# A change to a kernel

A Trainium2 kernel in raw Bass for eight cores. Each change is traced through the code before it is run; then its result is given, and at the end why.

## The inputs

From the reference program:

~~~python
D_MODEL = 1024
BATCH = 8
SEQ = 2048
DEPTH = 1
DEC_BATCH = 128
DEC_SEQ = 8
PAST_LEN = 16384
PAGE_SIZE = 128
D_A = D_MODEL
D_B = D_MODEL
K_A = 3
K_B = 31
PLE_DIM = 256
EPS = 1e-6
LN_EPS = 1e-5
SPLITS = [D_A, 2 * D_A, 3 * D_A, 4 * D_A,
          4 * D_A + D_B, 4 * D_A + 2 * D_B, 4 * D_A + 3 * D_B,
          4 * D_A + 3 * D_B + D_MODEL]
D_IN = 4 * D_A + 3 * D_B + 2 * D_MODEL
kernel_name = "hybrid_shortconv_conformer_conv_decoder_step"
def setup_inputs(seed: int = 0) -> dict:
    key = jax.random.key(seed)
    ks = jax.random.split(key, 24)
    f32 = jnp.float32
    def nrm(k, shape, scale):
        return jax.random.normal(k, shape, f32) * scale
    return {
        "x_prompt": nrm(ks[0], (BATCH, SEQ, D_MODEL), 1.0),
        "x_sample": nrm(ks[1], (DEC_BATCH, DEC_SEQ, D_MODEL), 1.0),
        "state_conv_a": nrm(ks[2], (DEPTH, DEC_BATCH, K_A - 1, D_A), 1.0),
        "state_conv_b": nrm(ks[3], (DEPTH, DEC_BATCH, K_B - 1, D_B), 0.5),
        "p_prompt": nrm(ks[4], (DEPTH, BATCH, SEQ, PLE_DIM), 1.0),
        "p_sample": nrm(ks[5], (DEPTH, DEC_BATCH, DEC_SEQ, PLE_DIM), 1.0),
        "g_mix": 1.0 + nrm(ks[6], (DEPTH, D_MODEL), 0.02),
        "w_in": nrm(ks[7], (DEPTH, D_MODEL, D_IN), D_MODEL ** -0.5),
        "w_conv_a": nrm(ks[8], (DEPTH, K_A, D_A), K_A ** -0.5),
        "w_out_a": nrm(ks[9], (DEPTH, D_A, D_MODEL), D_A ** -0.5),
        "w_conv_b": nrm(ks[10], (DEPTH, K_B, D_B), K_B ** -0.5),
        "b_conv_b": nrm(ks[11], (DEPTH, D_B), 0.02),
        "ln_g": 1.0 + nrm(ks[12], (DEPTH, D_B), 0.02),
        "ln_b": nrm(ks[13], (DEPTH, D_B), 0.02),
        "w_out_b": nrm(ks[14], (DEPTH, D_B, D_MODEL), D_B ** -0.5),
        "w_o": nrm(ks[15], (DEPTH, D_MODEL, D_MODEL), D_MODEL ** -0.5),
        "w_pe": nrm(ks[16], (DEPTH, PLE_DIM, D_MODEL), PLE_DIM ** -0.5),
        "g_ple": 1.0 + nrm(ks[17], (DEPTH, D_MODEL), 0.02),
        "w_pg": nrm(ks[18], (DEPTH, D_MODEL, D_MODEL), D_MODEL ** -0.5),
        "g_final": 1.0 + nrm(ks[19], (D_MODEL,), 0.02),
    }
~~~

## The kernel

This version passes the check below. Parts that the changes do not touch are left out, as marked.

~~~python
import contextlib
import numpy as np
import concourse.bass as bass
import concourse.mybir as mybir
from concourse.bass_utils import run_bass_kernel_spmd
F32 = mybir.dt.float32
BF16 = mybir.dt.bfloat16
AF = mybir.ActivationFunctionType
ALU = mybir.AluOpType
D = 1024
NCH = 8
EPS = 1e-6
LN_EPS = 1e-5
NTOK = 2176
NTB = 1152
V_GMIX, V_GPLE, V_BCONV, V_LNG, V_LNB = 0, 8, 16, 24, 32
V_WCA = 40
NV = 64
BLOCKS = [
    dict(row0=0, t0=0, wb=288, pb=256),
    dict(row0=1152, t0=512, wb=512, pb=512),
]
NP = 512
# ... lines 24 to 35 stand in the diff
NTA = 5
BORDER = [7, 0, 1, 2, 3, 4, 5, 6]
# ... lines 38 to 48 left out
class Block:
    def __init__(self, bi):
        blk = BLOCKS[bi]
        self.bi, self.row0, self.wb, self.pb = bi, blk["row0"], blk["wb"], blk["pb"]
        self.sw = self.wb - self.pb
        self.U = NP // self.pb
        self.uw = 2 * self.wb
        self.n = self.U * self.wb
        self.N = 2 * self.n
        self.last = bi == len(BLOCKS) - 1
# ... lines 59 to 62 left out
    def pcols(self, a):
        return a[:, :, 0:self.pb]
    def scols(self, a):
        return a[:, :, self.pb:self.wb]
# ... lines 67 to 82 left out
class Queue:
    def __init__(self, e, sems, tally, done):
        self.e, self.sems, self.tally, self.done, self.seen = e, sems, tally, done, {}
    def wait_ge(self, *steps):
        for step in steps:
            if step is not None:
                sem, n = self.tally.value(step)
                if self.seen.get(sem, 0) < n:
                    self.seen[sem] = n
                    self.e.wait_ge(self.sems[sem], n)
    def inc(self, *steps):
        self.tally.mark(self.done, 1, steps)
        return self.sems[self.done], 1
    def landed(self, sem, *steps):
        self.tally.mark(sem, 16, steps)
        return self.sems[sem], 16
# ... lines 99 to 111 left out
class Steps:
    def __init__(self, q, tally):
        self.q, self.tally, self.left, self.used = q, tally, {}, []
    def nothing(self, *a, **k):
        pass
# ... lines 117 to 123 stand in the diff
    out_proj = out_res = out_turn = emb = emb_act = emb_act_half = emb_add = final_scale = last_add = last_scale = state_out = nothing
def walk(v):
    left, weights = v.left, v.tally.weights
# ... lines 127 to 129 left out
    def new(what):
# ... lines 131 to 137 left out
    def emptied(un, *steps):
        left["ps", un[1]] = left["ps", un[1] + 1] = steps
# ... lines 140 to 146 left out
    def wuse(nm, j, c0=0):
# ... lines 148 to 187 left out
    def stat(src, after, half=False, sink=None):
# ... lines 189 to 201 left out
    def do_block(B):
        bi, U, nt, last = B.bi, B.U, B.nt, B.last
        nxt = [] if last else blocks[bi + 1].tiles
        count["tmp"] = count["wdif"] = 0
        ntmp = TW // B.uw
        def talloc():
            return new("tmp") % ntmp
        def tleft(t, *steps):
            left["tmp", t] = steps
        def product8(un, t, u, sis=(0, 1), src="u"):
            for si in sis:
                v.product(B, un, t, src, u, si)
        def proj(t, u, src="u"):
# ... lines 215 to 217 left out
        def halves(t, src, u, un):
            for si in range(2):
                for q in range(2):
# ... lines 221 to 227 stand in the diff
        def mm(un):
            return "mm", un[0], 1
# ... lines 230 to 241 left out
        def glu(j, u, bv, bg):
# ... lines 243 to 247 left out
            emptied(bg, ("glu.t", B.bi, j, u))
        def conv(j):
            t = wuse("cv", j), wuse("cw", j)
            parts = [palloc()] + ([palloc()] if B.sw else [])
# ... lines 252 to 263 stand in the diff
            if j == 0:
                v.square_sum(B, j, p, None)
# ... lines 266 to 274 left out
        def layer_stats():
# ... lines 276 to 344 left out
        def weight_sums(c0, ja, jb):
            ca, cb = c0 if type(c0) is tuple else (c0, c0)
            ta, tb = wuse("in", ja, ca), wuse("in", jb, cb)
            i = new("wdif") % 2
            d = ("wx" if ca != cb else "wd", i)
            v.weight_sums(B, (c0, ja), ta, tb, d)
            gw[c0, ja] = ta, tb, d
        def seven(key, keep, evac, fill, mid, order=(1, 0)):
            ta, tb, d = gw.pop(key)
# ... lines 354 to 386 left out
        def seven_gates(c0, ja, jb, fill, mid):
            ga, gb = tget(c0 == 8 or ja == 7), tget(c0 == 8 or jb == 7)
            key = c0, ja
# ... lines 390 to 399 left out
        def glu_late(j):
            t = wuse("in", j, 5)
            bg = proj(t, 0)
            wfree(t, mm(bg))
            glu(j, 0, held2[j], bg)
# ... lines 405 to 412 stand in the diff
            bh, bc = proj(th, 0), proj(tc, 0)
            short_s(j, 0, bh, bc)
# ... lines 415 to 429 left out
            def mid(end):
# ... lines 431 to 447 left out
        def z_part(j, u):
# ... lines 449 to 453 left out
            hv = halves(t, "u", u, un)
# ... lines 455 to 472 left out
        tg, tah, ready = {}, {}, {}
# ... lines 474 to 722 left out
            short_chunk(1)
        for j in range(2, NCH):
# ... lines 725 to 734 stand in the diff
            if j < 5:
                v.half_sums(B, (0, 1, 3)[j - 2])
        flush(pend_taps)
        if bi:
            lru = [0, 2, 1, 3]
        else:
            flush(pend_sums)
            conv(6)
            c = count["pair"]
            lru = [pairs[(c + i) % 4] for i in range(4)]
# ... lines 745 to 755 stand in the diff
            tmp_to_pool(left, B, i)
        if not bi:
            pg = pool.pop([i for i, t in enumerate(pool) if not t[2]][-1])
# ... lines 759 to 763 left out
        assert U == 1 or 0 in o0
        use_pairs(*o0)
# ... lines 766 to 771 stand in the diff
        use_pairs(1)
        touch(1)
        layer_stats()
        weight_sums(7, 4, 5)
# ... lines 776 to 844 left out
        got = out_proj(1)
# ... lines 846 to 875 left out
    for B in blocks:
        do_block(B)
def tmp_to_pool(left, B, i):
    key = "own", (i // 2 if B.U == 2 else i)
    left[key] = left.get(key, ()) + left.get(("tmp", i), ())
def emit(nc, tally):
    def din(name, shape):
        return nc.dram_tensor(name, shape, F32, kind="ExternalInput").ap()
    def dout(name, shape):
        return nc.dram_tensor(name, shape, F32, kind="ExternalOutput").ap()
# ... lines 886 to 892 stand in the diff
    w_cv = din("w_cv", [NCH, 128, D])
    w_cw = din("w_cw", [NCH, 128, D])
    w_o = din("w_o", [D, D])
    w_pg = din("w_pg", [D, D])
    w_pe = din("w_pe", [256, D])
    vecs_d = din("vecs", [128, NV])
    gfin_d = din("gfin", [128, D])
    gmix_d = din("gmix", [128, D])
    y_d = dout("y", [NTOK, D])
# ... lines 902 to 912 stand in the diff
        idb = sb("idb", [128, 128], BF16)
        onesf = sb("onesf", [128, 32], F32)
        vecs = sb("vecs", [128, NV], F32)
        gfin = sb("gfin", [128, D], F32)
        mhalf = sb("mhalf", [128, 1], F32)
        epsb = sb("epsb", [128, 1], F32)
        hista = sb("hista", [128, NCH, 32], F32)
        halo_s = sb("halo_s", [128, NCH, 2], F32)
        uT = sb("uT", [128, NCH, NTB], BF16)
        yaT = sb("yaT", [128, NCH, NTB], BF16)
# ... lines 923 to 929 stand in the diff
        wpg_t = regb[:, 2 * D + 2 * NTB:(NCH + 2) * D + 2 * NTB].rearrange("p (k m) -> p k m", m=D)
        wpe_t = regb[:, 0:2 * D].rearrange("p (k m) -> p k m", m=D)
        pT = regb[:, 2 * D:2 * D + 2 * NTB].rearrange("p (q t) -> p q t", t=NTB)
# ... lines 933 to 943 stand in the diff
        xs = [xsa[:, D * i:D * i + D] for i in range(NXS)]
        xsh = [t.rearrange("p (h m) -> p h m", h=2) for t in xs]
        x0 = [xsh[i] if i < NXS else AB[i - NXS] if i < NXS + 4 else xsh[0] for i in range(9)]
        mis = sb("mis", [128, SEXT0 + 16 * (1 + NPOS)], BF16)
# ... lines 948 to 954 left out
        pgo = [t[:, 12 * HMAX:12 * HMAX + D] for t in (xsb, mis)]
# ... lines 956 to 958 left out
        tmp = sb("tmp", [128, TW], F32)
# ... lines 960 to 963 left out
        vkeeps = [sb(f"vkeep{i}", [128, 2, 64], F32)[:] for i in range(3)]
        skeep = sb("skeep", [128, NCH, 34], F32)
        ps = st.enter_context(nc.psum_tensor("ps", [128, 8, 512], F32))
        psb = ps.bitcast(BF16)
        sem = {nm: st.enter_context(nc.semaphore(nm)) for nm in SEMAPHORES}
        def pp(B, un):
            return ps[:, un[1]:un[1] + 2, 0:B.wb]
        def tmp_at(B, t):
            return tmp[:, B.uw * t:B.uw * t + B.uw]
# ... lines 973 to 984 left out
        def vcol(off, j=0):
            return vecs[:, off + j:off + j + 1]
# ... lines 987 to 990 left out
        def shifted(rows, w, step, n):
            return bass.AP(tensor=rows.tensor, offset=rows.offset, ap=[[NG * w, 32], [step, 4], [1, n]])
# ... lines 993 to 1016 left out
        class Tensor(Steps):
# ... lines 1018 to 1028 left out
            def product(self, B, un, t, src, u, si, part=None):
                q, b = self.q, un[1] + si
                ks = range(NCH) if part is None else range(4 * part, 4 * part + 4)
                c0 = B.uw * u + B.wb * si
# ... lines 1033 to 1036 left out
                if src == "u":
                    q.wait_ge(*[("uT", B.bi, i) for i in range(c0 // 128, (c0 + B.wb + 127) // 128)])
# ... lines 1039 to 1045 left out
            def conv(self, B, j, t, parts):
                q, bi, w_ = self.q, B.bi, [ring[i % NRING] for i in t]
                q.wait_ge(("w", t[0]), ("w", t[1]), ("R", bi, j))
                for i, un in enumerate(parts):
# ... lines 1050 to 1061 stand in the diff
                                                start=(st == 0), stop=(st == 1),
                                                tile_position=(0, 32 * cg), skip_group_check=True)
                    mm.then_inc(*q.inc(("cvr", bi, j, i), *([("cv", bi, j)] if i == len(parts) - 1 else [])))
            def layer_stats(self, B, un, lt):
                q, w = self.q, B.N // 4
                for i, (src, nm) in enumerate(((accs, "accs"), (accq, "accq"))):
                    q.wait_ge("onesf", (nm, B.bi, 7, 0), (nm, B.bi, 7, 1), *self.left.get(("ps", un[1] + i), ()))
# ... lines 1069 to 1073 left out
            def seven(self, B, at, p, b, wsrc, usrc, s, first):
                q, bi, wb = self.q, B.bi, B.wb
                c0 = wb * s
# ... lines 1077 to 1084 left out
                if usrc[0] == "u":
                    k0, c0 = usrc[1], c0 + B.n * usrc[2]
# ... lines 1087 to 1144 left out
        class Scalar(Steps):
            def begin(self):
                q = self.q
                q.e.dma_start(out=vecs[:], in_=vecs_d).then_inc(*q.landed("vecs", "vecs"))
                q.wait_ge("mhalf")
                q.e.activation(out=ssq[:, 63:64], in_=mhalf[:], func=AF.Square)
            def stat(self, k, src, after, half, sink):
                q = self.q
                of = {"x0": x0, "xs": xsh, "A": Abuf, "B": Bbuf}[src[0]][src[1]]
                to = junk if sink is None else xn[sink]
# ... lines 1155 to 1157 left out
                q.e.activation(out=h2(to), in_=of, func=AF.Square, accum_out=ssq[:, k:k + 1]).then_inc(*q.inc(("sq", k)))
            def scale_x0(self, i, k, act):
                q = self.q
                if act:
                    q.wait_ge(("x0", i), ("rsd", k), ("turned", i - 4))
                    q.e.activation(out=h2(xo[i % 4]), in_=x0[i], func=AF.Copy, scale=rsd[:, k:k + 1]) \
                        .then_inc(*q.inc(("xo", i)))
            def glu(self, B, j, u, bv, bg, t):
                q = self.q
# ... lines 1167 to 1193 stand in the diff
                if j == 0:
                    q.wait_ge(*self.left.get("accq", ()))
                    q.e.activation(out=accq[:, r0:r0 + B.n], in_=cbuf[:, j, r0:r0 + B.n], func=AF.Square) \
                        .then_inc(*q.inc(("accq", B.bi, 0, p)))
                    return
                to = tmp_at(B, t) if type(t) is int else tile(B, t)
                q.wait_ge(*self.left.get(("tmp", t) if type(t) is int else t[0:2], ()))
                q.e.activation(out=to[:, 0:B.n], in_=cbuf[:, j, r0:r0 + B.n], func=AF.Square) \
                    .then_inc(*q.inc(("cc", B.bi, j, p)))
            def layer_stats(self, B, un, lt):
                q, w, bi = self.q, B.N // 4, B.bi
                t = tile(B, lt)
                tm, tv, ts = t[:, 0:w], t[:, w:2 * w], t[:, 2 * w:4 * w]
                q.wait_ge(("ls", bi, 0), *self.left.get(lt[0:2], ()))
                q.e.activation(out=tm, in_=ps[:, un[1], 0:w], func=AF.Copy, scale=-1.0 / D).then_inc(*q.inc(("ln.m", bi)))
# ... lines 1209 to 1211 left out
                q.e.activation(out=tv, in_=tv, func=AF.Ln, bias=epsb[:, 0:1]).then_inc(*q.inc(("ln.l", bi)))
# ... lines 1213 to 1294 left out
            def last_add(self, B, ti, be, c):
                q = self.q
                for h in range(2):
                    q.wait_ge(("E", B.bi, ti, h), *self.left.get("junk", ()))
                    q.e.activation(out=junk[:, 512 * h:512 * h + 512], in_=Bbuf[ti % 2][:, h], func=AF.Square,
                                   scale=1.0 / 32, accum_out=ssq[:, c + h:c + h + 1]).then_inc(*q.inc(("sq", c + h)))
# ... lines 1301 to 1306 left out
        class Vector(Steps):
# ... lines 1308 to 1324 left out
            def turn(self, i, b):
                q = self.q
                q.wait_ge("vecs", ("turned", i))
                q.e.tensor_tensor(out=uT[:, :, 128 * i:128 * i + 128],
                                  in0=psb[:, b, :].rearrange("p (k t) -> p k t", t=128),
                                  in1=vecs[:, V_GMIX:V_GMIX + 8].unsqueeze(2).to_broadcast([128, NCH, 128]),
                                  op=ALU.mult).then_inc(*q.inc(("uT", 0, i)))
            def glu(self, B, j, u, bv, bg, t):
                q, gj, v = self.q, 8 * B.bi + j, j % 2
                tg, pv, keep = B.two(tmp_at(B, t)), pp(B, bv), vkeeps[j % 3]
                q.wait_ge(("mm", bv[0], 1), ("glu.t", B.bi, j, u))
# ... lines 1336 to 1344 stand in the diff
                                               op0=ALU.add, op1=ALU.mult)
# ... lines 1346 to 1354 stand in the diff
                if B.last:
                    one = q.e.scalar_tensor_tensor(
# ... lines 1357 to 1378 stand in the diff
                if j == 0:
                    return
                tq = (tmp_at(B, t) if type(t) is int else tile(B, t))[:, 0:B.n]
# ... lines 1382 to 1384 left out
                q.e.tensor_tensor(out=accs[:, cols], in0=cbuf[:, 0, cols] if j == 1 else accs[:, cols],
                                  in1=cbuf[:, j, cols], op=ALU.add).then_inc(*q.inc(("accs", bi, j, p)))
# ... lines 1387 to 1389 left out
            def layer_stats(self, B, un, lt):
# ... lines 1391 to 1393 left out
                q.e.scalar_tensor_tensor(out=tv, in0=ps[:, un[1] + 1, 0:w], scalar=1.0 / D, in1=tv,
                                         op0=ALU.mult, op1=ALU.subtract).then_inc(*q.inc(("ln.d", B.bi)))
            def short_s(self, B, j, u, bh, bc, t):
# ... lines 1397 to 1401 left out
                one = q.e.tensor_tensor(out=B.rows(sext[:, :, 1:1 + NPOS], u), in0=B.split(pc), in1=B.split(th), op=ALU.mult)
                if B.sw:
                    one = q.e.tensor_tensor(out=sexts[:, 32 + 64 * u:96 + 64 * u].rearrange("p (s n) -> p s n", s=2),
                                            in0=B.scols(pc), in1=B.scols(th), op=ALU.mult)
                one.then_inc(*q.inc(("s", B.bi, j, u)))
            def short_taps(self, B, j, u, t, has0):
# ... lines 1408 to 1413 left out
                parts = [[(k, p0, out(t2), src) for k, p0, out, src in taps(B, j, u)]]
# ... lines 1415 to 1417 left out
                for i, ops in enumerate(parts):
                    before = None
                    for k, p0, o, src in ops:
# ... lines 1421 to 1425 left out
                        one = q.e.tensor_scalar(out=o, in0=src, scalar1=wt[0], scalar2=None, op0=ALU.mult) if k == 0 else \
                            q.e.scalar_tensor_tensor(out=o, in0=src, scalar=wt[k], in1=o, op0=ALU.mult, op1=ALU.add)
                        one.then_inc(*q.inc((*name, i, k, p0), *([(*name, i, 2)] if (k, p0) == ops[-1][0:2] else [])))
            def short_gate(self, B, j, u, t, z):
                q = self.q
                q.wait_ge(("tp", B.bi, j, u, 1 if B.sw else 0, 2), ("z", B.bi, j, u), *self.left.get("yaT", ()))
                q.e.tensor_tensor(out=B.rng(yaT[:, j], u).rearrange("p (s n) -> p s n", s=2), in0=B.two(tmp_at(B, t)),
                                  in1=B.two(tmp_at(B, z)), op=ALU.mult).then_inc(*q.inc(("ya", B.bi, j, u)))
            def branch_z(self, B, j, u, bz, bb, t):
                q, tz = self.q, B.two(tmp_at(B, t))
                q.wait_ge(("mm", bb[0], 1), ("zs", B.bi, j, u))
                q.e.tensor_tensor(out=tz, in0=pp(B, bb), in1=tz, op=ALU.mult).then_inc(*q.inc(("z", B.bi, j, u)))
# ... lines 1438 to 1446 left out
            def weight_sums(self, B, key, ta, tb, d):
                q = self.q
                name = "gw", B.bi, *key
                d0, d1, d2 = dif[d[0]][d[1]]
# ... lines 1451 to 1457 stand in the diff
                q.e.tensor_tensor(out=W[:, 0:512], in0=W[:, 512:D], in1=W[:, 0:512], op=ALU.subtract) \
                    .then_inc(*q.inc((*name, 2)))
                q.wait_ge((*name, 1))
                q.e.tensor_tensor(out=d2, in0=A[:, 512:D], in1=d1, op=ALU.subtract).then_inc(*q.inc((*name, 3)))
            def seven_plus(self, B, at, n, to, b, kp):
                q, wb = self.q, B.wb
# ... lines 1464 to 1467 left out
            def seven_mul(self, B, at, h, tz, tv, src, step):
# ... lines 1469 to 1471 left out
                q.e.tensor_tensor(out=a, in0=tmp_at(B, tv)[:, 0:B.n] if src is None else ps[:, src, 0:B.wb], in1=a,
                                  op=ALU.mult).then_inc(*q.inc(("ev", *at, 1, h), *([("z", B.bi, at[2], 0)] if h else [])))
            def norm(self, B, j, u):
                q, c = self.q, B.rng(cbuf[:, j], u)
                q.wait_ge(("c", B.bi, j), ("ln", B.bi, u, 0))
                q.e.tensor_tensor(out=c, in0=c, in1=B.rng(accs, u), op=ALU.mult).then_inc(*q.inc(("n0", B.bi, j, u)))
# ... lines 1478 to 1550 left out
        class Pool(Steps):
# ... lines 1552 to 1556 left out
            def load_weight(self, t, key):
                q, k = self.q, t % NRING
                nm, c0, j = key
                src = w_in[c0 * NCH + j, :, :] if nm == "in" else {"oa": w_oa, "ob": w_ob, "cv": w_cv, "cw": w_cw}[nm][j, :, :]
                q.wait_ge(*self.left.get(("ring", k), ()))
                q.e.dma_start(out=ring[k][:, :], in_=src).then_inc(*q.landed(f"ring{k}", ("w", t)))
            def stat(self, k, src, after, half, sink):
                q, f = self.q, 4.0 if half else 1.0
                q.wait_ge(("sq", k))
                q.e.tensor_scalar(out=msq[:, k:k + 1], in0=ssq[:, k:k + 1], scalar1=f / D, scalar2=f * EPS,
                                  op0=ALU.mult, op1=ALU.add).then_inc(*q.inc(("msq", k)))
                q.wait_ge("mhalf", ("msq", k))
                q.e.tensor_tensor(out=rsd[:, k:k + 1], in0=msq[:, k:k + 1], in1=mhalf[:, 0:1], op=ALU.pow) \
# ... lines 1570 to 1588 stand in the diff
                q.wait_ge(("ln.m", B.bi), ("ln.r", B.bi))
                q.e.tensor_tensor(out=t[:, 3 * w:4 * w], in0=t[:, 0:w], in1=t[:, 2 * w:3 * w], op=ALU.mult) \
                    .then_inc(*q.inc(("ln.x", B.bi)))
            def short_in(self, B, j):
                q = self.q
                q.wait_ge(("keep", 0, j) if B.bi else "halo", *self.left.get("sext", ()))
                one = q.e.tensor_copy(out=sext[:, 6:8, 0:1], in_=halo_s[:, j, :].unsqueeze(2))
                if B.sw:
                    q.wait_ge("hista")
                    one = q.e.tensor_copy(out=sexts[:, 0:32], in_=hista[:, j, :])
                one.then_inc(*q.inc(("sx", B.bi, j)))
            def short_keep(self, B, j):
                q = self.q
                sk = skeep[:, j, :].rearrange("p (s w) -> p s w", s=2)
                to = sk[:, :, 0:1] if B.last else halo_s[:, j, :].unsqueeze(2)
                q.wait_ge(("s", B.bi, j, B.U - 1), ("sx", B.bi, j))
                one = q.e.tensor_copy(out=to, in_=sext[:, 6:8, NPOS:NPOS + 1])
                if B.sw:
                    one = q.e.tensor_copy(out=sk[:, :, 1:17], in_=sexts[:, 128:160].rearrange("p (s w) -> p s w", s=2))
                one.then_inc(*q.inc(("keep", B.bi, j)))
            def last_weight(self, B, nm, k):
                q = self.q
                to, src = {"wo": (wo_t, w_o), "wpe": (wpe_t, w_pe)}[nm]
# ... lines 1612 to 1632 left out
        class Sync(Steps):
            def x0_in(self, i):
                q = self.q
                sem_ = f"x0_{i}" if i < NXS + 4 else "xs0"
                q.e.dma_start(out=x0[i], in_=h2(x_d[128 * i:128 * i + 128, :])).then_inc(*q.landed(sem_, ("x0", i)))
            def begin(self):
# ... lines 1639 to 1642 left out
                q.e.dma_start(out=hista[:], in_=sa_d).then_inc(*q.landed("hista", "hista"))
# ... lines 1644 to 1646 left out
            def load_x(self, u, slot, row):
                q = self.q
                q.wait_ge(*self.left.get(("xs", slot), ()))
# ... lines 1650 to 1678 stand in the diff
                q.wait_ge(("ln.x", bi))
                q.e.dma_start(out=lnd[bi].rearrange("q (g w) -> g q w", g=4),
                              in_=tile(B, lt)[0:128:32, 2 * w:4 * w].rearrange("p (q w) -> p q w", q=2)) \
                    .then_inc(*q.landed("lnw", ("lnw", bi)))
                q.wait_ge(("lnw", bi))
                for u in range(B.U):
                    for i, dst in enumerate((accs, accq)):
                        q.e.dma_start(out=B.rng(dst, u),
                                      in_=lnd[bi][i:i + 1, B.uw * u:B.uw * u + B.uw].to_broadcast([128, B.uw])) \
                            .then_inc(*q.landed(f"ln{i}{u}", ("ln", bi, u, i)))
            def gate_weight_in(self, k):
# ... lines 1690 to 1694 left out
                q.e.dma_start(out=gate_in(PG, k), in_=w_pg[128 * k:128 * k + 128, :]) \
                    .then_inc(*q.landed(f"pgs{k % 2}", ("pgs", k)))
# ... lines 1697 to 1706 left out
            def load_gfin(self):
                q = self.q
                q.wait_ge(("pgm", 6))
                q.e.dma_start(out=gfin[:], in_=gfin_d).then_inc(*q.landed("gfin", "gfin"))
            def load_gmix(self, B, gm):
                q = self.q
                q.wait_ge(*self.left.get(gm[0:2], ()))
                q.e.dma_start(out=tile(B, gm)[:, 0:D], in_=gmix_d).then_inc(*q.landed("gmix", "gmix"))
            def transpose_next(self, B, what, ti, to):
                q, i = self.q, ti % 2
                if what == "uT":
                    q.wait_ge(("xn", ti))
                    q.e.dma_start_transpose(out=uT[:, :, 128 * ti:128 * ti + 128], in_=xn[i]) \
                        .then_inc(*q.landed(f"tr{i}", ("uT", 1, ti)))
                else:
                    q.wait_ge(("xb", B.bi, ti, 1), *self.left.get(("u2", i), ()))
                    q.e.dma_start_transpose(out=u2Ts[i][:], in_=xb[i]).then_inc(*q.landed(f"u2{i}", ("u2T", B.bi, ti)))
            def final_scale(self, B, ti, k):
                q, row0 = self.q, B.tiles[ti]
                q.wait_ge(("D", B.bi, ti))
                q.e.dma_start(out=h2(y_d[row0:row0 + 128, :]), in_=Bbuf[ti % 2]) \
# ... lines 1728 to 1734 stand in the diff
                q.e.dma_start(out=sk_d, in_=skeep[:]).then_inc(*q.landed("sk", "sk"))
            def last_scale(self, B, ti, c):
                q, row0 = self.q, B.tiles[ti]
                q.wait_ge(("lg", 0))
                q.e.dma_start(out=y_d[row0:row0 + 128, 0:512], in_=Bbuf[ti % 2][:, 0]).then_inc(*q.landed("yl0", ("yl", 0)))
            def end(self):
                n0, n1 = ntiles
                self.q.wait_ge(("yl", 0), ("yl", 1), "sk", "hist", *[("ko", 8 + j) for j in range(5, 8)],
# ... lines 1743 to 1757 left out
        def _(e):
            sp = Sync(Queue(e, sem, tally, "sp_done"), tally)
            walk(sp)
            sp.end()
# ... lines 1762 to 1768 stand in the diff
           g_mix, w_in, w_conv_a, w_out_a, w_conv_b, b_conv_b, ln_g, ln_b,
           w_out_b, w_o, w_pe, g_ple, w_pg, g_final):
    f = lambda a: np.ascontiguousarray(np.asarray(a, dtype=np.float32))
# ... lines 1772 to 1787 left out
    for st, sh, pi, po in np.ndindex(2, 4, 8, 8):
# ... lines 1789 to 1799 left out
    gord = (128 * np.arange(8)[:, None] + np.arange(128).reshape(NG, 4).T.reshape(1, 128)).reshape(D)
# ... lines 1801 to 1803 left out
    ginv = np.argsort(gord)
# ... lines 1805 to 1809 left out
    for c in range(NC):
# ... lines 1811 to 1814 left out
        m["x"] = np.concatenate([x_prompt[c], xs_], axis=0)[rows]
        m["pT"] = np.ascontiguousarray(np.concatenate([p_prompt[0, c], ps_], axis=0)[rows].T).reshape(2, 128, NTOK)
        sa = state_conv_a[0, s0:s0 + 16]
# ... lines 1818 to 1824 stand in the diff
    res = run_bass_kernel_spmd(_CACHE["nc"], in_maps, core_ids=list(range(NC)))
    R = res.results
    yo = [R[c]["y"][inv] for c in range(NC)]
# ... lines 1828 to 1830 left out
    def sk(c):
        return R[c]["sk"].transpose(1, 0, 2).reshape(D, 2, 17)
    nca_p = np.stack([sk(c)[:, :, 0].T for c in range(NC)], axis=0)[None]
# ... lines 1834 to 1840 stand in the diff
    out = (y_prompt, y_sample, nca_p, ncb_p, nca_s, ncb_s)
    return tuple(np.ascontiguousarray(o, dtype=np.float32) for o in out)
~~~

## The check

Each version is built for the chip and then run in the instruction-level simulator with its race detector on. The run must end, and the outputs must be finite and agree with the reference within bounds. A version can fail by a data race, a semaphore race, a deadlock, NaN or inf, wrong values, a read of memory that it has not written, or a refusal by the build. The simulator fills memory that was never written with NaN and refuses most reads of bytes that still belong to an earlier tile.

## Change 1, to the kernel above

~~~diff
--- before.py
+++ after.py
@@ -24,12 +24,11 @@
 NPOS = 128
 HV = 4
 WP = HV + NPOS
-WS = 5 * 16
 NG = 32
 NRING = 14
 NXS = 4
 TW = 6 * D
-RP, RS = NG * WP, NG * WS
+RP, RS = NG * WP, 2 * NG * 16
 SEXT0 = 6 * D
 HMAX = NTB // 2
 XT0 = 2 * HMAX
@@ -117,7 +116,7 @@
     begin = identity = load_x0 = fill = stat = scale_x0 = turn = load_weight = load_x = sample_hist = nothing
     last_weight = gate_weight_in = gate_weight_scale = gate_weight_load = nothing
     scale_next = transpose_next = load_gmix = load_gfin = load_p = carry_state = drain = nothing
-    product = glu = glu_out = conv = conv_out = square_sum = layer_stats = layer_spread = nothing
+    product = glu = glu_out = conv = conv_out = conv_bias = square_sum = layer_stats = layer_spread = nothing
     short_in = short_s = short_tap0 = short_taps = short_gate = short_keep = branch_z = nothing
     half_sums = weight_sums = seven = seven_copy = seven_plus = seven_gate = seven_silu = seven_mul = nothing
     norm = norm_silu = silu_z = yb_mul = gate_tanh = merge = merge_sum = nothing
@@ -221,7 +220,7 @@
                     v.product(B, un, t, src, u, si, q)
                     if (si, q) != (1, 1):
                         yield
-        pend_taps, pend_sums, pend_fin = [], [], []
+        pend_taps, pend_sums, pend_fin, pend_bias = [], [], [], []
         def flush(work):
             while work:
                 work.pop(0)()
@@ -252,12 +251,17 @@
             v.conv(B, j, t, parts)
             for ti in t:
                 wfree(ti, ("cv", bi, j))
-            ts = talloc() if B.sw else None
-            v.conv_out(B, j, parts, ts)
+            ts, tm = talloc() if B.sw else None, []
+            while j == NCH - 1 and len(tm) < U:
+                tm = [t for t in tm if t != ntmp - 1] + [talloc()]
+            v.conv_out(B, j, parts, tm, ts)
             for i, un in enumerate(parts):
-                emptied(un, ("ca", bi, j, i))
+                emptied(un, ("ta", bi, j, i))
+            for t in tm:
+                tleft(t, ("tb", bi, j, 0))
             if B.sw:
-                tleft(ts, ("tb", bi, j, 1))
+                tleft(ts, ("c", bi, j))
+            pend_bias.append(lambda: v.conv_bias(B, j, ts))
             for p in range(2):
                 pend_sums.append(lambda *a, p=p: square_sum(j, p, *a))
         def square_sum(j, p, take=None):
@@ -405,8 +409,8 @@
             v.glu_out(B, j)
         def short_pair(j, filler):
             flush(pend_taps)
+            weight_sums((3, 0), j, j)
             flush(pend_sums)
-            weight_sums((3, 0), j, j)
             v.short_in(B, j)
             use_pairs(1 if j > 1 else 0, 3)
             th, tc = wuse("in", j, 2), wuse("in", j, 1)
@@ -725,10 +729,12 @@
             if bi:
                 use_pairs(0)
                 glu_late(j)
+                flush(pend_bias)
                 short_pair(j, value(j + 1) if j < NCH - 1 else gate_gen(0))
                 continue
             conv(j - 2)
             glu_proj(j)
+            flush(pend_bias)
             short_chunk(j)
             if j + 1 < NCH:
                 v.sample_hist(j + 1)
@@ -745,11 +751,14 @@
         use_pairs(*lru)
         if not bi:
             gate_plain(0)
-        flush(pend_sums)
+            flush(pend_bias)
+            flush(pend_sums)
         gate_plain(1)
+        flush(pend_bias)
         if not bi:
             v.half_sums(B, 2)
         weight_sums(7, 2, 3)
+        flush(pend_sums)
         use_pairs(*(lru[0:2] if U == 2 else lru[2:3]))
         conv(7)
         for i in range(ntmp):
@@ -766,6 +775,7 @@
         touch(*o0)
         queue(("a", 0))
         rest()
+        flush(pend_bias)
         mids = [lambda f=f: f(tget) for f in pend_sums]
         pend_sums.clear()
         gates("a", 7, 2, 3, ("a", 1), mids=mids)
@@ -886,7 +896,7 @@
     x_d = din("x", [NTOK, D])
     pT_d = din("pT", [2, 128, NTOK])
     sa_d = din("sa", [128, NCH, 32])
-    sb_d = din("sb", [D, 512])
+    sb_d = din("sb", [NCH, 128, RS])
     w_in = din("w_in", [9 * NCH, 128, D])
     w_oa = din("w_oa", [NCH, 128, D])
     w_ob = din("w_ob", [NCH, 128, D])
@@ -902,11 +912,11 @@
     vk_d = dout("vk", [D, 2, 16])
     vs_d = dout("vs", [D, 2, 64])
     sk_d = dout("sk", [128, NCH, 34])
-    hist_d = dout("hist", [D, 512])
+    hist_d = dout("hist", [D, RS // 2])
     vd = [nc.dram_tensor(f"vd{i}", [NCH, 8, 128, WP], BF16).ap() for i in range(2)]
     lnd = [nc.dram_tensor(f"lnd{i}", [2, Block(i).N], F32).ap() for i in range(2)]
     wpgd = nc.dram_tensor("wpgd", [NCH, 128, D], BF16).ap()
-    vsd = nc.dram_tensor("vsd", [NCH, 8, 128, WS], BF16).ap()
+    vsd = nc.dram_tensor("vsd", [NCH, 128, RS], BF16).ap()
     with contextlib.ExitStack() as st:
         def sb(name, shape, dt):
             return st.enter_context(nc.sbuf_tensor("t_" + name, shape, dt))
@@ -923,7 +933,7 @@
         cbuf = sb("cbuf", [128, NCH, NTB], F32)
         cbufb = cbuf.bitcast(BF16)
         ring = [sb(f"ring{i}", [128, D], BF16) for i in range(NRING)]
-        reg = sb("reg", [128, RP + RS], F32)
+        reg = sb("reg", [128, ((NCH + 2) * D + 2 * NTB) // 2], F32)
         regb = reg.bitcast(BF16)
         R = [regb[:, RP * i:RP * (i + 1)] for i in range(2)]
         Rs = [regb[:, 2 * RP + RS * i:2 * RP + RS * (i + 1)] for i in range(2)]
@@ -933,11 +943,11 @@
         wo_t = cbufb[:, :, NTB:NTB + D]
         AB = [cbuf[:, 2 * i:2 * i + 2, 0:512] for i in range(4)]
         Abuf, Bbuf = AB[0:2], AB[2:4]
-        vta = sb("vt", [128, 2 * 8 * (WP + WS)], BF16)
+        vta = sb("vt", [128, 2 * 1536], BF16)
         vtf = [vta[:, 8 * WP * i:8 * WP * (i + 1)].rearrange("p (s w) -> p s w", s=8) for i in range(2)]
         vt = [t[:, :, HV:WP] for t in vtf]
-        vts = [vta[:, 16 * WP + 8 * WS * i:16 * WP + 8 * WS * (i + 1)] for i in range(2)]
-        vth, vtn = [[t[:, a:b].rearrange("p (s w) -> p s w", s=8) for t in vts] for a, b in ((0, 512), (512, 640))]
+        vtn = [vta[:, 16 * WP + 128 * i:16 * WP + 128 * (i + 1)] for i in range(2)]
+        halo_v = sb("halo_v", [128, NCH, 8, HV], BF16)
         sexts = sb("sexts", [128, 160], F32)[:]
         xsa = sb("xs", [128, NXS * D], F32)
         xsb = xsa.bitcast(BF16)
@@ -1050,12 +1060,12 @@
                     if i:
                         q.wait_ge(("Rs", bi, j))
                     q.wait_ge(*self.left.get(("ps", un[1]), ()), *self.left.get(("ps", un[1] + 1), ()))
-                    src, wr, first, n = ((R[j % 2], WP, HV, NPOS), (Rs[j % 2], WS, 16, 16))[i]
+                    src, n = ((R[j % 2], NPOS), (Rs[j % 2], 16))[i]
                     for k in range(8):
                         for st in range(2):
                             for cg in range(4):
                                 g = 8 * cg + k
-                                c0 = wr * g + (0, first)[i] + (0 if i else first) - st * (16 if i else 1)
+                                c0 = RS // 2 * st + 16 * g if i else WP * g + HV - st
                                 o = ps[32 * cg:32 * cg + 32, un[1], 32 * k:32 * k + n] if i else \
                                     ps[32 * cg:32 * cg + 32, un[1] + k // 4, n * (k % 4):n * (k % 4) + n]
                                 mm = q.e.matmul(o, lhsT=w_[st][:, 32 * g:32 * g + 32], rhs=src[:, c0:c0 + n],
@@ -1167,27 +1177,18 @@
                 q.wait_ge(("mm", bg[0], 1), *self.left.get(("tmp", t), ()))
                 q.e.activation(out=B.two(tmp_at(B, t)), in_=pp(B, bg), func=AF.Tanh, scale=0.5) \
                     .then_inc(*q.inc(("glu.t", B.bi, j, u)))
-            def conv_out(self, B, j, parts, ts):
-                q = self.q
-                for i, un in enumerate(parts):
-                    q.wait_ge(("tb", B.bi, j, i))
-                    c = cbuf[:, j, 0:B.N].rearrange("p (s n) -> p s n", s=2 * B.U)
-                    end = [("c", B.bi, j)] if i == len(parts) - 1 else []
-                    if i == 0:
-                        for u in range(2):
-                            src = ps[:, un[1]:un[1] + 2, :].rearrange("p b (x a l) -> p a (b x) l", a=8, l=32)
-                            to = c[:, B.U * u:B.U * u + B.U, 0:B.pb].rearrange("p s (a x l) -> p s a x l", x=4, l=32)
-                            for h in range(B.U):
-                                na = 4 // B.U
-                                a0 = 4 * u + na * h
-                                q.e.activation(out=to[:, h], in_=src[:, a0:a0 + na], func=AF.Identity, scale=0.5,
-                                               bias=vcol(V_BCONV, j)) \
-                                    .then_inc(*q.inc(*([("ca", B.bi, j, 0), *end] if (u, h) == (1, B.U - 1) else [])))
-                    else:
-                        src = ps[:, un[1], 0:256].rearrange("p (s a l) -> p s a l", s=4, l=32)[:, :, :, 0:16]
-                        to = c[:, :, B.pb:B.wb].rearrange("p s (a l) -> p s a l", l=16)
-                        q.e.activation(out=to, in_=src, func=AF.Identity, scale=0.5, bias=vcol(V_BCONV, j)) \
-                            .then_inc(*q.inc(("ca", B.bi, j, 1), *end))
+            def conv_bias(self, B, j, ts):
+                q = self.q
+                c = cbuf[:, j, 0:B.N].rearrange("p (s n) -> p s n", s=2 * B.U)
+                q.wait_ge(("tb", B.bi, j, 0))
+                q.e.activation(out=B.pcols(c), in_=B.pcols(c), func=AF.Identity, scale=0.5, bias=vcol(V_BCONV, j)) \
+                    .then_inc(*q.inc(*([] if B.sw else [("c", B.bi, j)])))
+                if B.sw:
+                    q.wait_ge(("tb", B.bi, j, 1))
+                    src = tmp_at(B, ts)[:, 256:512].rearrange("p (s a l) -> p s a l", s=4, l=32)[:, :, :, 0:16]
+                    to = B.scols(c).rearrange("p s (a l) -> p s a l", l=16)
+                    q.e.activation(out=to, in_=src, func=AF.Identity, scale=1.0, bias=vcol(V_BCONV, j)) \
+                        .then_inc(*q.inc(("c", B.bi, j)))
             def square_sum(self, B, j, p, t):
                 q, r0 = self.q, B.n * p
                 q.wait_ge(("c", B.bi, j))
@@ -1336,9 +1337,7 @@
                 if gj >= 2:
                     q.wait_ge(("vd", gj - 2))
                     if gj - 2 < NCH:
-                        q.wait_ge(("vdh", gj - 2))
-                    if B.sw:
-                        q.wait_ge(("vsd", gj - 2))
+                        q.wait_ge(("vh", gj - 2))
                 if B.bi:
                     q.wait_ge(*self.left.get(("wd", j % 2), ()))
                 one = q.e.scalar_tensor_tensor(out=B.rows(vt[v], u), in0=B.split(tg), scalar=1.0, in1=B.split(pv),
@@ -1346,9 +1345,6 @@
                 if gj >= 3:
                     q.wait_ge(("ko", gj - (3 if j >= 3 else (2, 2, 5)[j])))
                 if B.sw:
-                    q.e.scalar_tensor_tensor(
-                        out=vts[v][:, 512 + 64 * u:576 + 64 * u].rearrange("p (s n) -> p s n", s=2), in0=B.scols(tg), scalar=1.0,
-                        in1=B.scols(pv), op0=ALU.add, op1=ALU.mult)
                     one = q.e.scalar_tensor_tensor(
                         out=keep[:, u, :].rearrange("p (s n) -> p s n", s=2), in0=B.scols(tg), scalar=1.0,
                         in1=B.scols(pv), op0=ALU.add, op1=ALU.mult)
@@ -1357,22 +1353,32 @@
                         out=keep[:, :, 0:16].rearrange("p s (a n) -> p s a n", n=4), in0=B.split(tg)[:, :, :, NPOS - 4:],
                         scalar=1.0, in1=B.split(pv)[:, :, :, NPOS - 4:], op0=ALU.add, op1=ALU.mult)
                 one.then_inc(*q.inc(("glu", B.bi, j, u)))
-            def conv_out(self, B, j, parts, ts):
+            def conv_out(self, B, j, parts, tm, ts):
                 q, bi = self.q, B.bi
-                sides = []
-                for i, un in enumerate(parts):
-                    if i == 0:
-                        got, mid = ps[:, un[1]:un[1] + 2, :], cbuf[:, j, 0:1024]
-                        q.wait_ge(("cvr", bi, j, 0), *self.left.get(("c", j), ()))
+                mid = [tmp[:, B.uw * tm[0]:B.uw * tm[0] + 1024] if tm else cbuf[:, j + 1, 0:1024]]
+                q.wait_ge(("cvr", bi, j, 0), *self.left.get(("c", j), ()))
+                for key in [("tmp", t) for t in tm] or [("c", j + 1)]:
+                    q.wait_ge(*self.left.get(key, ()))
+                q.e.transpose(out=mid[0], in_=ps[:, parts[0][1]:parts[0][1] + 2, :]).then_inc(*q.inc(("ta", bi, j, 0)))
+                if B.sw:
+                    mid.append(tmp_at(B, ts)[:, 0:256])
+                    q.wait_ge(("cvr", bi, j, 1), *self.left.get(("tmp", ts), ()))
+                    q.e.transpose(out=mid[1], in_=ps[:, parts[1][1], 0:256]).then_inc(*q.inc(("ta", bi, j, 1)))
+                c = B.pcols(cbuf[:, j, 0:B.N].rearrange("p (s n) -> p s n", s=2 * B.U))
+                q.wait_ge(("ta", bi, j, 0))
+                for a in range(B.U):
+                    if B.U == 2:
+                        src = mid[0].rearrange("p (k x s a c) -> p a (x s) k c", k=8, x=4, a=2, c=4)[:, a]
+                        to = c[:, :, NPOS * a:NPOS * a + NPOS].rearrange("p s (x l) -> p x s l", x=4)
                     else:
-                        got, mid = ps[:, un[1], 0:256], tmp_at(B, ts)[:, 0:256]
-                        q.wait_ge(("cvr", bi, j, 1), *self.left.get(("tmp", ts), ()))
-                    sides.append((got, mid))
-                    q.e.transpose(out=mid, in_=got).then_inc(*q.inc(("ta", bi, j, i)))
-                for i, (got, mid) in enumerate(sides):
-                    q.wait_ge(("ta", bi, j, i))
-                    q.e.transpose(out=got, in_=mid.rearrange("p (k x c) -> p x k c", k=8, c=4)) \
-                        .then_inc(*q.inc(("tb", bi, j, i)))
+                        src = mid[0].rearrange("p (k x c) -> p x k c", k=8, c=4)
+                        to = cbuf[:, j, 0:B.N].rearrange("p (h x l) -> p x h l", x=4, l=32)
+                    one = q.e.transpose(out=to, in_=src)
+                one.then_inc(*q.inc(("tb", bi, j, 0)))
+                if B.sw:
+                    q.wait_ge(("ta", bi, j, 1))
+                    q.e.transpose(out=tmp_at(B, ts)[:, 256:512], in_=mid[1].rearrange("p (k x c) -> p x k c", k=8, c=4)) \
+                        .then_inc(*q.inc(("tb", bi, j, 1)))
             def square_sum(self, B, j, p, t):
                 q, bi = self.q, B.bi
                 cols = slice(B.n * p, B.n * p + B.n)
@@ -1451,7 +1457,7 @@
                 A, W = ring[ta % NRING], ring[tb % NRING]
                 q.wait_ge(("w", ta), ("w", tb), *self.left.get(d, ()))
                 if d[0] == "wd":
-                    q.wait_ge(*[("vd", 8 * B.bi + i) for i in (6, 7)], *[("vdh", i) for i in (6, 7) if not B.bi])
+                    q.wait_ge(*[("vd", 8 * B.bi + i) for i in (6, 7)], *[(nm, i) for nm in ("vh", "vsd") for i in (6, 7) if not B.bi])
                 q.e.tensor_tensor(out=d0, in0=W[:, 0:512], in1=A[:, 0:512], op=ALU.subtract).then_inc(*q.inc((*name, 0)))
                 q.wait_ge((*name, 0))
                 q.e.tensor_tensor(out=d1, in0=W[:, 512:D], in1=d0, op=ALU.subtract).then_inc(*q.inc((*name, 1)))
@@ -1570,19 +1576,22 @@
                     .then_inc(*q.inc(("rsd", k)))
             def sample_hist(self, j):
                 q = self.q
-                if j >= 2:
-                    q.wait_ge(("vsd", j - 2))
-                q.e.dma_start(out=vts[j % 2][:, 0:512], in_=sb_d[128 * j:128 * j + 128, :]) \
-                    .then_inc(*q.landed(f"vts{j % 2}", ("vtsh", j)))
+                q.e.dma_start(out=vsd[j], in_=sb_d[j]).then_inc(*q.landed(f"vts{j % 2}", ("vtsh", j)))
             def glu_out(self, B, j):
                 q, gj = self.q, 8 * B.bi + j
-                keep, hist = vkeeps[j % 3][:, :, 0:64 if B.sw else 16], vts[j % 2][:, 0:512]
+                keep, v = vkeeps[j % 3][:, :, 0:64 if B.sw else 16], j % 2
+                if B.bi:
+                    q.wait_ge(("vd", gj - 2), ("vh", j), *self.left.get(("wd", 0), ()), *self.left.get(("wd", 1), ()))
+                    q.e.tensor_copy(out=vtf[v][:, :, 0:HV], in_=halo_v[:, j]).then_inc(*q.inc(("vh", gj)))
                 q.wait_ge(("glu", B.bi, j, B.U - 1))
+                if not B.bi:
+                    q.e.tensor_copy(out=halo_v[:, j], in_=vt[v][:, :, NPOS - HV:]).then_inc(*q.inc(("vh", gj)))
                 q.e.tensor_scalar(out=keep, in0=keep, scalar1=0.5, scalar2=None, op0=ALU.mult).then_inc(*q.inc(("vk", gj)))
                 if B.sw:
-                    q.wait_ge(("vtsh", j))
-                    q.e.tensor_scalar(out=hist, in0=hist, scalar1=2.0, scalar2=None, op0=ALU.mult) \
-                        .then_inc(*q.inc(("vt2", j)))
+                    q.wait_ge(("vk", gj))
+                    if j >= 2:
+                        q.wait_ge(("vsd", j - 2))
+                    q.e.tensor_copy(out=vtn[v], in_=vkeeps[j % 3].rearrange("p s n -> p (s n)")).then_inc(*q.inc(("vn", j)))
             def layer_stats(self, B, un, lt):
                 q, w = self.q, B.N // 4
                 t = tile(B, lt)
@@ -1650,29 +1659,24 @@
                 q.e.dma_start(out=xs[slot], in_=x_d[row:row + 128, :]).then_inc(*q.landed(f"xs{slot}", ("x", u)))
             def glu_out(self, B, j):
                 q, bi, v = self.q, B.bi, j % 2
-                gj, h0 = 8 * bi + j, HV if bi else 0
-                q.wait_ge(("vtz", v), ("glu", bi, j, B.U - 1))
-                q.e.dma_start(out=vd[bi][j, :, :, h0:].rearrange("s p w -> p s w"), in_=vtf[v][:, :, h0:]) \
-                    .then_inc(*q.landed(f"vd{v}", ("vd", gj)))
-                if not B.last:
-                    q.e.dma_start(out=vd[bi + 1][j, :, :, 0:HV].rearrange("s p w -> p s w"), in_=vt[v][:, :, NPOS - HV:]) \
-                        .then_inc(*q.landed(f"vdh{v}", ("vdh", gj)))
+                gj = 8 * bi + j
+                q.wait_ge(("vh", gj) if bi else ("vtz", v), ("glu", bi, j, B.U - 1))
+                q.e.dma_start(out=vd[bi][j].rearrange("s p w -> p s w"), in_=vtf[v]).then_inc(*q.landed(f"vd{v}", ("vd", gj)))
                 if B.sw:
-                    q.wait_ge(("vt2", j))
-                    for (a, b), part in (((0, 64), vth[v]), ((64, 80), vtn[v])):
-                        q.e.dma_start(out=vsd[j, :, :, a:b].rearrange("s p w -> p s w"), in_=part) \
-                            .then_inc(*q.landed(f"vsd{v}", *([("vsd", gj)] if a else [])))
+                    q.wait_ge(("vn", j), ("vtsh", j))
+                    new = vsd[j].rearrange("(a b s) (h g n) -> s h b g a n", a=8, b=4, h=2, n=16)[3, 0]
+                    for c4 in range(4):
+                        q.e.dma_start(out=new[c4], in_=vtn[v][32 * c4:32 * c4 + 32, :].rearrange("p (s n) -> p s n", s=8)) \
+                            .then_inc(*q.landed(f"vsd{v}", *([("vsd", gj)] if c4 == 3 else [])))
                 q.wait_ge(("vk", gj))
                 q.e.dma_start(out=(vs_d if B.sw else vk_d)[128 * j:128 * j + 128, :, :],
                               in_=vkeeps[j % 3][:, :, 0:64 if B.sw else 16]).then_inc(*q.landed(f"vk{j % 3}", ("ko", gj)))
                 q.wait_ge(("vd", gj), *self.left.get(("R", v), ()))
-                if bi:
-                    q.wait_ge(("vdh", j))
                 q.e.dma_start(out=R[v][:, HV - 1:RP], in_=shifted(vd[bi][j], WP, 1, RP - HV + 1)) \
                     .then_inc(*q.landed(f"R{v}", ("R", bi, j)))
                 if B.sw:
                     q.wait_ge(("vsd", gj))
-                    q.e.dma_start(out=Rs[v][:, 0:RS - 48], in_=shifted(vsd[j], WS, 16, RS - 48)) \
+                    q.e.dma_start(out=Rs[v], in_=vsd[j]) \
                         .then_inc(*q.landed(f"Rs{v}", ("Rs", bi, j)))
             def layer_spread(self, B, lt):
                 q, w, bi = self.q, B.N // 4, B.bi
@@ -1728,7 +1732,7 @@
                     .then_inc(*q.landed(f"y{ti % 2}", ("y", B.bi, ti)))
             def carry_state(self):
                 q = self.q
-                q.e.dma_start(out=hist_d, in_=sb_d).then_inc(*q.landed("hist", "hist"))
+                q.e.dma_start(out=hist_d.rearrange("(j p) n -> j p n", p=128), in_=sb_d[:, :, 0:RS // 2]).then_inc(*q.landed("hist", "hist"))
             def state_out(self):
                 q = self.q
                 q.wait_ge(("keep", 0, 7), ("keep", 1, 7))
@@ -1762,7 +1766,7 @@
 SEMAPHORES = ["pe_done", "act_done", "dve_done", "pool_done", "vecs", "hista", "lnw", "gfin", "gmix", "pT", "sk",
               "hist"] + [f"ring{i}" for i in range(NRING)] + [f"xs{i}" for i in range(NXS)] + \
     [f"{nm}{i}" for nm in ("x0_", "wo", "wpg") for i in range(8)] + [f"vk{i}" for i in range(3)] + \
-    [f"{nm}{i}" for nm in ("vts", "wpe", "pgs", "pgo", "ln0", "ln1", "vd", "vdh", "vsd", "R", "Rs", "tr", "u2", "y", "yl")
+    [f"{nm}{i}" for nm in ("vts", "wpe", "pgs", "pgo", "ln0", "ln1", "vd", "vsd", "R", "Rs", "tr", "u2", "y", "yl")
      for i in range(2)]
 _CACHE = {}
 def kernel(x_prompt, x_sample, state_conv_a, state_conv_b, p_prompt, p_sample,
@@ -1818,7 +1822,11 @@
         m["sa"] = np.ascontiguousarray(sa.transpose(2, 1, 0).reshape(8, 128, 32).transpose(1, 0, 2))
         sb_ = np.zeros((16, 32, D), np.float32)
         sb_[:, 2:] = state_conv_b[0, s0:s0 + 16]
-        m["sb"] = np.ascontiguousarray(sb_.reshape(16, 4, 8, D).transpose(3, 2, 1, 0)[gord]).reshape(D, 512)
+        hv = sb_.reshape(16, 4, 8, D).transpose(3, 2, 1, 0)[gord].reshape(NCH, 4, NG, 8, 4, 16).transpose(0, 3, 1, 4, 2, 5)
+        hs = np.zeros((NCH, 8, 4, 4, 2, NG, 16), np.float32)
+        hs[:, :, :, :, 0] = hv[:, :, :, [1, 2, 3, 0]]
+        hs[:, :, :, 0, 1] = hv[:, :, :, 0]
+        m["sb"] = hs.reshape(NCH, 128, RS)
         in_maps.append(m)
     if "nc" not in _CACHE:
         _CACHE["nc"] = build_program()
@@ -1834,7 +1842,8 @@
     nca_s = np.concatenate([sk(c)[:, :, 1:].transpose(2, 1, 0) for c in range(NC)], axis=0)[None]
     ncb_p = np.stack([R[c]["vk"][ginv].reshape(D, 8, 4).transpose(2, 1, 0).reshape(32, D)[2:] for c in range(NC)], axis=0)[None]
     def nb(c):
-        h = R[c]["hist"][ginv].reshape(D, 8, 4, 16).transpose(3, 2, 1, 0).reshape(16, 32, D)[:, 10:]
+        h = R[c]["hist"].reshape(NCH, 8, 4, 4, NG, 16)[:, :, :, [3, 0, 1, 2]].transpose(0, 2, 4, 1, 3, 5)
+        h = h.reshape(D, 8, 4, 16)[ginv].transpose(3, 2, 1, 0).reshape(16, 32, D)[:, 10:]
         v = R[c]["vs"][ginv].reshape(D, 8, 16).transpose(2, 1, 0)
         return np.concatenate([h, v], axis=1)
     ncb_s = np.concatenate([nb(c) for c in range(NC)], axis=0)[None]
~~~

### Trace

1. Hunks in order.
   - Constants: `WS` goes; `RS = 2 * NG * 16` = 1024 (was 2560).
   - `conv_bias` is a new step, queued in `pend_bias`. `conv` takes extra tmp slots `tm` for j=7, and PSUM is released at `ta`.
   - `short_pair` and the tail move `flush` calls.
   - DRAM: `sb` [8,128,1024], `hist`, `vsd` [8,128,1024]. SBUF: `reg`, `vta`, `vtn` and a new `halo_v`.
   - Tensor `conv` changes its `c0` for samples. Scalar `conv_out` is replaced by `conv_bias`. Vector `glu` drops the sample write and some waits. Vector `conv_out` transposes through cbuf j+1 or tmp into cbuf j. `weight_sums` changes its waits.
   - Pool `sample_hist` becomes a casting DRAM-to-DRAM DMA without a wait. Pool `glu_out` copies the halo and fills `vtn`.
   - SP `glu_out`: one vd DMA, four vsd DMAs, a plain Rs load. The `vdh` semaphores go. The host packs and unpacks to match.

2. Sizes. `RP` = 32*132 = 4224, so R and Rs end at 8448+2048 = 10496 bf16, and `wpg_t` ends at 10*1024+2304 = 12544. `reg` holds exactly 12544. In `vta`, `vtn` ends at 2112+256 = 2368 of 3072. `reg` and `vta` shrink by 2048 and 640 bytes a partition, and `halo_v` adds 512. Space closes.

3. Is the sample packing right? `hv` becomes (j, a, b, s, g, n). Half 0 holds time blocks 1, 2, 3 and a slot at s=3. SP fills that slot through `"(a b s) (h g n) -> s h b g a n"`, `[3, 0]`, a [4,32,8,16] view; `new[c4]` takes 32 partitions of `vtn` as [32,8,16].
   - The matmul reads `RS // 2 * st + 16 * g`: 512 columns a half. Half 1 is non-zero only at s=0. With 31 taps and eight phases, four blocks lie in st=0 and only the oldest in st=1, so s=1..3 there need no data. The lines filling the weights are left out, but this geometry requires no other term.
   - The `hist` unpacking `[3, 0, 1, 2]` inverts the host order. The indices close.

4. Is the scale right? `vtn` copies `keep` after `vk`, which halved it, and history is no longer doubled. Samples use `scale=1.0`, and prompt columns still carry the factor and use `scale=0.5`. This closes.

5. Are the two Vector transposes the same permutation as before? For U=2 the old block index was x*8 + 2*s + a, landing at row s, column 128a+32x+l. The new source `(k x s a c)`, sliced at a, gives (x s) blocks, and the output `p x s l` at `NPOS * a` puts them at the same place. For U=1 block x*8+h goes to 128h+32x+l, as before. Sample blocks land in `tmp[256:512]`, inside uw=576. Values close.

6. Does the intermediate collide? For j<7 it is cbuf j+1, not yet computed, guarded by `self.left.get(key, ())` for `("c", j + 1)`. The lines setting that key are left out. `conv_out(j+1)` first waits for its own `ta` on `dve_done`, a count later than `tb` of j, so the old intermediate has been read. For j=7 with U=2, two adjacent slots give 1152 columns for 1024; the comprehension drops slot ntmp-1 so the pair never wraps. PSUM is released at `ta`, and no later reader of it remains.

7. Can the deferred bias block Scalar on itself? `ts` is released at `("c", bi, j)`. In the block 0 loop, `conv(j - 2); glu_proj(j); flush(pend_bias)` leaves little time against ten slots. For conv(7) the flush follows `rest()`, whose body is left out. The printed order puts bias before the sums at every visible flush. No cycle is shown.

8. Halo. Block 0 copies `vt` to `halo_v` and marks `vh`. Vector at gj waits for `vh` gj-2 and `vd` gj-2 before overwriting. Block 1 waits for `("vd", gj - 2), ("vh", j)` and both wd releases, writes the four columns, and SP waits for `vh` gj. At gj=8 these are vd 6 and vh 0. vd[1] is now fully written by one DMA. This closes.

9. Can `keep` be overwritten while Pool reads it for `vtn`? Vector waits for `ko` of the slot's last user (gj-3 for j>=3; at gj=8, `ko` 6; at gj=10, `ko` 5). SP issues that `ko` DMA after waiting for `("vn", j)`, so it closes. `vtn[v]` reuse waits for vsd j-2, and `weight_sums` waits for `vh` and `vsd` of 6 and 7 before reusing that memory.

10. `sample_hist`. Before, it held `if j >= 2: q.wait_ge(("vsd", j - 2))`. Now it issues at once, `.then_inc(*q.landed(f"vts{j % 2}", ("vtsh", j)))`. The destination `vsd[j]` is distinct per j, so the bytes do not need the wait. The semaphore is still shared by parity: vts1 counts transfers 1, 3, 5, 7 at totals 16, 32, 48, 64. Is transfer j+2 issued only after SP has passed its wait for j?

11. First loop trip, j=2: `conv(0)`, `glu_proj(2)`, bias, `short_chunk(2)`, then `sample_hist(3)`. Transfer 3 increments vts1, where SP's wait `("vtsh", 1)` needs 16.
    - Pool `glu_out(2)` waits for `glu` 2 and `("vsd", 0)`. The latter proves SP passed vtsh 0, which is on vts0, the other semaphore.
    - `glu` 2 needs `vd` 0 and `vh` 0, and the projection follows conv(0), which needs Rs 0. SP reaches vtsh 1 only later, in its `glu_out(1)`.
    - `short_in` and `short_keep` for j=2 wait for Vector and Pool steps. `vk` 2 is Pool's own.
    No printed edge orders SP's wait for transfer 1 before transfer 3 is issued.

12. Middle trip, j=4: Pool `glu_out(4)` waits for vsd 2, and `glu` 4 waits for `vd` 2 and `ko` 1. Rs 2 comes through conv(2). `sample_hist(5)` then increments vts1 beside transfer 3, for which vsd 3 would be the proof; Pool waits for that only at `glu_out(5)`, after issuing 5. At j=6, transfer 7 stands beside 5 with only vsd 4 known. The distance is one short every time; the removed line gave precisely vsd j-2.

13. Does the shared Pool queue order them? The Trainium skill's DMA page says a DMA's 16 counts come from engines that finish independently, and that with two DMAs in flight on one semaphore a wait can pass before the earlier has fully landed. Issue order on Pool does not repair that. SP could see 16 from a mixture of transfers 1 and 3, then write the new samples into `vsd[1]` and load Rs while history is still landing. Hidden weight-load waits might add an edge, but releases traced by j=2 come from earlier Tensor work, and conv(1) is traced only at j=3.

14. Neighbouring semaphores. `vsd{v}` gets 64 per j, marked on the fourth DMA, and SP waits for it before the Rs load, so j+2 is ordered. `vd{v}` and `Rs{v}` are waited for before reuse by SP or by conv. Only vts lost its guard.

15. Packing, transposes, halo and sizes hold on the printed lines. The first fault met is `sample_hist(3)` incrementing vts1 with no order against SP's wait for `vtsh` 1, possible on every run. The forecast is a semaphore race. The remaining doubt is an edge in the lines left out.

Verdict before the run: it fails with a semaphore race (chance of passing: 22 in 100).

### Result

The version failed with a semaphore race.

~~~text
SemaphoreRace: Pool (I-10089) increments semaphore 157:vts0 from 16 to 32 and is not ordered after SP (I-10801)'s wait for it >= 16, which can be met by Pool (I-10058) (incremented it to 16) and also by this update: on hardware the wait may pass after either.
~~~

## Trying a fix

Steps 10 to 13 found this. The message shows it on `vts0`: Pool's transfer 2 raises 16 to 32, unordered after SP's wait of 16 for `("vtsh", 0)`. A repair must separate the counts; one semaphore per transfer keeps the immediate issue that the change wanted.

~~~diff
--- before.py
+++ after.py
@@ -1577,5 +1577,5 @@
             def sample_hist(self, j):
                 q = self.q
-                q.e.dma_start(out=vsd[j], in_=sb_d[j]).then_inc(*q.landed(f"vts{j % 2}", ("vtsh", j)))
+                q.e.dma_start(out=vsd[j], in_=sb_d[j]).then_inc(*q.landed(f"vts{j}", ("vtsh", j)))
             def glu_out(self, B, j):
                 q, gj = self.q, 8 * B.bi + j
@@ -1766,6 +1766,6 @@
 SEMAPHORES = ["pe_done", "act_done", "dve_done", "pool_done", "vecs", "hista", "lnw", "gfin", "gmix", "pT", "sk",
               "hist"] + [f"ring{i}" for i in range(NRING)] + [f"xs{i}" for i in range(NXS)] + \
-    [f"{nm}{i}" for nm in ("x0_", "wo", "wpg") for i in range(8)] + [f"vk{i}" for i in range(3)] + \
-    [f"{nm}{i}" for nm in ("vts", "wpe", "pgs", "pgo", "ln0", "ln1", "vd", "vsd", "R", "Rs", "tr", "u2", "y", "yl")
+    [f"{nm}{i}" for nm in ("x0_", "wo", "wpg", "vts") for i in range(8)] + [f"vk{i}" for i in range(3)] + \
+    [f"{nm}{i}" for nm in ("wpe", "pgs", "pgo", "ln0", "ln1", "vd", "vsd", "R", "Rs", "tr", "u2", "y", "yl")
      for i in range(2)]
 _CACHE = {}
~~~

Each of `vts0` to `vts7` rises once, from 0 to 16, so no later transfer can meet or disturb SP's wait. Destinations `vsd[j]` are distinct, and no wait is added that could close a cycle. Six more semaphores give 91 in the list. The remaining risk is a second fault hidden by the first, in the transposes, the moved flushes or the left-out slot releases. Chance of passing: 74 in 100.

The patched version passed the check.

The run confirms that the race on `vts0` is gone and that the moved flushes, transposes and semaphore list pass; the patched version was not run on a chip. The patch cures the fault and keeps the immediate issue, at the price of six semaphores. "A repair must separate the counts" is too strict: a Pool wait that puts transfer j+2 after SP's wait for j would also serve. The odd transfers are mended by the same line.

## Why change 1 failed

The deciding rule is the message's, and the Trainium skill's DMA page agrees: with two DMAs in flight on one semaphore, a wait can pass before the earlier one has fully landed. Before the change, Pool's own wait for `vtsh` in `glu_out(j)` protected these lines, since Pool issued transfer j+2 behind it. The change removed `q.wait_ge(("vsd", j - 2))` from `sample_hist` and also moved the wait for `vtsh` from Pool to SP, so Pool no longer waits for the history itself. A chip would be exposed to harm too (not run): SP could write new samples into `vsd[0]` and load `Rs` while the history still lands, leaving stale data in `Rs`, or the oldest history block, which the host packs into that slot, over the new samples.

The trace in hindsight. Step 10 decided it, by asking whether transfer j+2 on a parity semaphore follows SP's wait for j; step 13 gave the mechanism.

Step 15 is false: "The first fault met is `sample_hist(3)` incrementing vts1". The message names the other parity, with transfer 2 against SP's wait for transfer 0. Step 11 began at transfer 3 and never tested transfer 2, whose call is in left-out lines.

The vts1 pairs of steps 11 and 12 were not reported; the patched version gives every transfer its own semaphore, so they are gone as well. Steps 6 and 7 rested partly on left-out lines, and step 13 on releases not printed. The passing run settles the doubts about packing, transposes, halo and deadlock for the simulator only.

To carry over. When a change gives each DMA its own destination and drops the buffer-reuse wait, check whether the DMAs still share a completion semaphore, and start with the first pair on each one: the later DMA's increments must be ordered after the consumer's wait for the earlier or after the increments that this wait counts; otherwise the two need separate semaphores or one wait for the total of both.
